# Issue order of the tensor engine in the attention and output phase, and which of the layer's paths is built

A Trainium2 kernel in Tile, reviewed for correctness before it was run.

## The reference

~~~python
import math
import jax, jax.numpy as jnp
from jax import lax
import numpy as np
D_MODEL = 1024
BATCH = 1
SEQ = 1024
DEPTH = 1
CHUNK = 64
Q_BLOCK = 128
D_MIX = D_MODEL
DIFF_HEADS = 4
DIFF_QK_DIM = 64
DIFF_V_DIM = 2 * DIFF_QK_DIM
DIFF_WIDTH = DIFF_HEADS * DIFF_V_DIM
MLA_HEADS = 4
MLA_Q_RANK = 256
MLA_KV_RANK = 128
MLA_NOPE_DIM = 128
MLA_ROPE_DIM = 64
MLA_QK_DIM = MLA_NOPE_DIM + MLA_ROPE_DIM
MLA_V_DIM = 128
MLA_WIDTH = MLA_HEADS * MLA_V_DIM
ROPE_THETA = 10000.0
REL_BUCKETS = 32
REL_MAX_DIST = 128
RMS_EPS = 1e-6
NEG_INF = -1e30
COL_DIFF_Q = DIFF_HEADS * 2 * DIFF_QK_DIM
COL_DIFF_K = DIFF_HEADS * 2 * DIFF_QK_DIM
COL_DIFF_V = DIFF_WIDTH
COL_MLA_CQ = MLA_Q_RANK
COL_MLA_CKV = MLA_KV_RANK
COL_MLA_KR = MLA_ROPE_DIM
COL_GATE = D_MIX
IN_COLS = COL_DIFF_Q + COL_DIFF_K + COL_DIFF_V + COL_MLA_CQ + COL_MLA_CKV + COL_MLA_KR + COL_GATE
kernel_name = "hybrid_diffattn_mla_parallel_heads"
def _rms_norm(x, g):
    xf = x.astype(jnp.float32)
    y = xf * lax.rsqrt(jnp.mean(xf * xf, axis=-1, keepdims=True) + RMS_EPS)
    return (y * g.astype(jnp.float32)).astype(x.dtype)
def _rope(x, cos, sin):
    x1, x2 = jnp.split(x, 2, axis=-1)
    return jnp.concatenate([x1 * cos - x2 * sin, x2 * cos + x1 * sin], axis=-1).astype(x.dtype)
def _t5_bucket(rel):
    nb = REL_BUCKETS // 2
    max_exact = nb // 2
    ret = jnp.where(rel > 0, nb, 0)
    n = jnp.abs(rel)
    nf = jnp.maximum(n, 1).astype(jnp.float32)
    large = max_exact + (jnp.log(nf / max_exact) / math.log(REL_MAX_DIST / max_exact)
                         * (nb - max_exact)).astype(jnp.int32)
    large = jnp.minimum(large, nb - 1)
    return ret + jnp.where(n < max_exact, n, large)
def setup_inputs(seed: int = 0) -> dict:
    key = jax.random.key(seed)
    ks = jax.random.split(key, 24)
    f32 = jnp.float32
    nrm = lambda k, shape, s: jax.random.normal(k, shape, f32) * s
    gain = lambda k, shape: 1.0 + 0.1 * jax.random.normal(k, shape, f32)
    x = jax.random.normal(ks[0], (BATCH, SEQ, D_MODEL), f32)
    c = jax.random.normal(ks[1], (BATCH, D_MODEL), f32)
    offset = jax.random.randint(ks[2], (BATCH, 1), 0, 1024, dtype=jnp.int32) * CHUNK
    positions = (offset + jnp.arange(SEQ, dtype=jnp.int32)[None, :]).astype(jnp.int32)
    return {
        "x": x,
        "c": c,
        "positions": positions,
        "rel_bias": nrm(ks[3], (REL_BUCKETS, DIFF_HEADS), 0.5),
        "ada_w": nrm(ks[4], (DEPTH, D_MODEL, 3 * D_MODEL), 0.5 * D_MODEL ** -0.5),
        "ada_b": nrm(ks[5], (DEPTH, 3 * D_MODEL), 0.02),
        "norm_g": gain(ks[6], (DEPTH, D_MODEL)),
        "w_in": nrm(ks[7], (DEPTH, D_MODEL, IN_COLS), D_MODEL ** -0.5),
        "diff_q_norm": gain(ks[8], (DEPTH, DIFF_QK_DIM)),
        "diff_k_norm": gain(ks[9], (DEPTH, DIFF_QK_DIM)),
        "diff_lambda": nrm(ks[10], (DEPTH, 4, DIFF_QK_DIM), 0.1),
        "diff_sub_norm": gain(ks[11], (DEPTH, DIFF_V_DIM)),
        "mla_q_a_norm": gain(ks[12], (DEPTH, MLA_Q_RANK)),
        "mla_kv_a_norm": gain(ks[13], (DEPTH, MLA_KV_RANK)),
        "w_uq": nrm(ks[14], (DEPTH, MLA_Q_RANK, MLA_HEADS * MLA_QK_DIM), MLA_Q_RANK ** -0.5),
        "w_uk": nrm(ks[15], (DEPTH, MLA_KV_RANK, MLA_HEADS * MLA_NOPE_DIM), MLA_KV_RANK ** -0.5),
        "w_uv": nrm(ks[16], (DEPTH, MLA_KV_RANK, MLA_HEADS * MLA_V_DIM), MLA_KV_RANK ** -0.5),
        "mla_q_norm": gain(ks[17], (DEPTH, MLA_QK_DIM)),
        "mla_k_norm": gain(ks[18], (DEPTH, MLA_QK_DIM)),
        "w_out": nrm(ks[19], (DEPTH, D_MIX, D_MODEL), D_MIX ** -0.5),
    }
def _layer(x, c, positions, rel_bias, layer_idx, ada_w, ada_b, norm_g, w_in,
           diff_q_norm, diff_k_norm, diff_lambda, diff_sub_norm,
           mla_q_a_norm, mla_kv_a_norm, w_uq, w_uk, w_uv, mla_q_norm, mla_k_norm, w_out):
    B, S, _ = x.shape
    mod = jax.nn.silu(c) @ ada_w + ada_b
    shift, scale, gate = jnp.split(mod, 3, axis=-1)
    h = _rms_norm(x, norm_g) * (1.0 + scale[:, None, :]) + shift[:, None, :]
    proj = h @ w_in
    cuts = np.cumsum([COL_DIFF_Q, COL_DIFF_K, COL_DIFF_V, COL_MLA_CQ, COL_MLA_CKV, COL_MLA_KR])
    dq, dk, dv, cq, ckv, kr, g = jnp.split(proj, [int(v) for v in cuts], axis=-1)
    dq = _rms_norm(dq.reshape(B, S, DIFF_HEADS, 2, DIFF_QK_DIM), diff_q_norm)
    dk = _rms_norm(dk.reshape(B, S, DIFF_HEADS, 2, DIFF_QK_DIM), diff_k_norm)
    dv = dv.reshape(B, S, DIFF_HEADS, DIFF_V_DIM)
    lam_init = 0.8 - 0.6 * math.exp(-0.3 * (layer_idx - 1))
    lam_f = diff_lambda.astype(jnp.float32)
    lam = (jnp.exp(jnp.sum(lam_f[0] * lam_f[1])) - jnp.exp(jnp.sum(lam_f[2] * lam_f[3]))
           + lam_init)
    half = MLA_ROPE_DIM // 2
    inv_freq = ROPE_THETA ** (-jnp.arange(half, dtype=jnp.float32) / half)
    ang = positions.astype(jnp.float32)[:, :, None] * inv_freq
    cos, sin = jnp.cos(ang), jnp.sin(ang)
    q_m = (_rms_norm(cq, mla_q_a_norm) @ w_uq).reshape(B, S, MLA_HEADS, MLA_QK_DIM)
    q_nope, q_pe = q_m[..., :MLA_NOPE_DIM], q_m[..., MLA_NOPE_DIM:]
    q_pe = _rope(q_pe, cos[:, :, None, :], sin[:, :, None, :])
    ckv_n = _rms_norm(ckv, mla_kv_a_norm)
    k_nope = (ckv_n @ w_uk).reshape(B, S, MLA_HEADS, MLA_NOPE_DIM)
    v_m = (ckv_n @ w_uv).reshape(B, S, MLA_HEADS, MLA_V_DIM)
    k_pe = jnp.broadcast_to(_rope(kr, cos, sin)[:, :, None, :], (B, S, MLA_HEADS, MLA_ROPE_DIM))
    q_m = _rms_norm(jnp.concatenate([q_nope, q_pe], axis=-1), mla_q_norm)
    k_m = _rms_norm(jnp.concatenate([k_nope, k_pe], axis=-1), mla_k_norm)
    key_chunk = positions // CHUNK
    diff_scale = DIFF_QK_DIM ** -0.5
    mla_scale = MLA_QK_DIM ** -0.5
    def attend_block(i):
        q0 = i * Q_BLOCK
        qpos = lax.dynamic_slice_in_dim(positions, q0, Q_BLOCK, axis=1)
        allowed = key_chunk[:, None, :] <= (qpos // CHUNK)[:, :, None]
        bucket = _t5_bucket(positions[:, None, :] - qpos[:, :, None])
        bias = jnp.transpose(rel_bias[bucket], (0, 3, 1, 2)).astype(jnp.float32)
        dq_b = lax.dynamic_slice_in_dim(dq, q0, Q_BLOCK, axis=1)
        logit_d = jnp.einsum('bqhcd,bkhcd->bchqk', dq_b, dk).astype(jnp.float32) * diff_scale
        logit_d = jnp.where(allowed[:, None, None], logit_d + bias[:, None], NEG_INF)
        p_d = jax.nn.softmax(logit_d, axis=-1)
        attn_d = p_d[:, 0] - lam * p_d[:, 1]
        o_d = jnp.einsum('bhqk,bkhd->bqhd', attn_d.astype(dv.dtype), dv)
        o_d = _rms_norm(o_d, diff_sub_norm) * (1.0 - lam_init)
        q_b = lax.dynamic_slice_in_dim(q_m, q0, Q_BLOCK, axis=1)
        logit_m = jnp.einsum('bqhd,bkhd->bhqk', q_b, k_m).astype(jnp.float32) * mla_scale
        logit_m = jnp.where(allowed[:, None], logit_m, NEG_INF)
        p_m = jax.nn.softmax(logit_m, axis=-1)
        o_m = jnp.einsum('bhqk,bkhd->bqhd', p_m.astype(v_m.dtype), v_m)
        return jnp.concatenate([o_d.reshape(B, Q_BLOCK, DIFF_WIDTH),
                                o_m.reshape(B, Q_BLOCK, MLA_WIDTH)], axis=-1)
    n_blocks = S // Q_BLOCK
    mixed = lax.map(attend_block, jnp.arange(n_blocks, dtype=jnp.int32))
    mixed = jnp.transpose(mixed, (1, 0, 2, 3)).reshape(B, S, D_MIX)
    out = (mixed * jax.nn.silu(g)) @ w_out
    return x + gate[:, None, :] * out
def reference(x, c, positions, rel_bias, ada_w, ada_b, norm_g, w_in, diff_q_norm, diff_k_norm,
              diff_lambda, diff_sub_norm, mla_q_a_norm, mla_kv_a_norm, w_uq, w_uk, w_uv,
              mla_q_norm, mla_k_norm, w_out):
    for l in range(DEPTH):
        x = _layer(x, c, positions, rel_bias, l + 1, ada_w[l], ada_b[l], norm_g[l], w_in[l],
                   diff_q_norm[l], diff_k_norm[l], diff_lambda[l], diff_sub_norm[l],
                   mla_q_a_norm[l], mla_kv_a_norm[l], w_uq[l], w_uk[l], w_uv[l],
                   mla_q_norm[l], mla_k_norm[l], w_out[l])
    return x
_drawn_inputs = setup_inputs
def setup_inputs(seed=0):
    import zlib
    import numpy as np
    out = dict(_drawn_inputs(seed))
    spreads = {}
    factors = {'rel_bias': 3.541,
     'ada_b': 5.018,
     'norm_g': 4.028,
     'diff_q_norm': 8.0,
     'diff_k_norm': 8.0,
     'diff_lambda': 8.0,
     'diff_sub_norm': 4.566,
     'mla_q_a_norm': 8.0,
     'mla_kv_a_norm': 8.0,
     'w_uq': 4.119,
     'w_uk': 4.461,
     'mla_q_norm': 8.0,
     'mla_k_norm': 8.0}
    for name, (base, spread) in spreads.items():
        noise = np.random.default_rng([zlib.crc32(name.encode()), seed]).standard_normal(out[name].shape)
        drawn = base * np.exp(spread * noise) if base else spread * noise
        out[name] = __import__('jax').numpy.asarray(drawn.astype(out[name].dtype))
    for name, factor in factors.items():
        out[name] = (out[name] * factor).astype(out[name].dtype)
    return out
~~~

## The kernel before

This version passed the check below.

Parts that the change does not touch are left out, as marked.

~~~python
import math
from contextlib import ExitStack
import concourse.bass as bass
import concourse.tile as tile
from concourse import mybir
from concourse.masks import make_identity
F32 = mybir.dt.float32
F32R = mybir.dt.float32r
I32 = mybir.dt.int32
AF = mybir.ActivationFunctionType
ALU = mybir.AluOpType
AX = mybir.AxisListType
PSUM = bass.MemoryType.PSUM
DRAM = bass.MemoryType.DRAM
P = 128
S = 1024
D = 1024
NT = S // P
KT = D // P
EPS = 1e-6
BIG = 2.0 ** 100
MAGIC = 12582912.0
THRESH = (1, 2, 3, 4, 5, 6, 7, 8, 12, 16, 23, 32, 46, 64, 91)
LAM_INIT = 0.8 - 0.6 * math.exp(-0.3 * 0)
CQ, CKV = 256, 128
COL_DQ, COL_DK, COL_DV, COL_MLA, COL_G = 0, 512, 1024, 1536, 1984
INV_2PI_LIMBS = 6
W1 = 7
MID = 4
BANKS = {"a": 2, "b": 3, "c": 2, "t": 1}
GMIN = -88.0
FIRST = "acactc"
FILL = (1, 1, 1, 1, 1, 1, 1, 1, 1, 1, 0, 0)
STAGES = {"st": 2, "mst": 3}
EVAC = 300
WRAW = 5
W_LONG, W_ALL = 3, 8
PARTIAL = 2
ORDER = (12, 13, 14, 16, 15, 17, 18, 19)
M0_LOAD = 10
BIAS_AT = 4
BIAS_BUFS = 2
GAINS = 4
class Fused:
# ... lines 45 to 50 left out
    def pool(self, ctx, name, bufs=1, **kw):
        return ctx.enter_context(self.tc.tile_pool(name=self.pre + name, bufs=bufs, **kw))
# ... lines 53 to 57 left out
    def rstd(self, out, ss, scale, pool, tag="rs"):
        a, v = self.nc.scalar.activation, self.nc.vector
        n = out.shape[1]
        x = pool.tile([P, 8], F32, name="rsx", tag=f"{tag}vx", bufs=6)[:, :n]
        t = pool.tile([P, 8], F32, name="rst", tag=f"{tag}vt", bufs=6)[:, :n]
# ... lines 63 to 73 left out
    def constants(self):
        nc, i = self.nc, self.i
        c = self.c = self.pool(self.ctx, "const")
        self.eps_t = c.tile([P, 1], F32, name="eps_t")
        nc.vector.memset(self.eps_t, EPS)
        self.ident_r, self.ones_r = (c.tile([P, P], F32R, name=n) for n in ("ident_r", "ones_r"))
# ... lines 80 to 91 left out
    def scratch(self, tag):
        return self.tmp.tile([P, 512], F32, name="scr", tag=tag, bufs=STAGES[tag])
# ... lines 94 to 102 left out
    def gain_products(self):
        nc, c, t = self.nc, self.c, self.gains
        v = nc.vector
        self.gd = c.tile([P, 64], F32, name="gd")
        self.gm = c.tile([P, 64], F32, name="gm")
        cols = c.tile([P, 6], F32, name="cols2")
        self.mqa, self.mkva, self.gsub, self.gmc = cols[:, 0:2], cols[:, 2:3], cols[:, 3:4], cols[:, 4:5]
        self.nlam = c.tile([P, 1], F32, name="nlam")
# ... lines 111 to 126 left out
    def rope_tables(self):
        nc, i, c = self.nc, self.i, self.c
        v = nc.vector
        self.cc = self.tmp.tile([P, NT, 64], F32, name="cc")
        self.sc = self.tmp.tile([P, NT, 64], F32, name="sc")
# ... lines 132 to 201 left out
    def prologue(self):
# ... lines 203 to 208 left out
        self.sg_d = spill.tile([8, P, S], F32, name="sg_d")
        self.gate_d = spill.tile([1, D], F32, name="gate_d")
        self.vec_d = spill.tile([2, 4, 512], F32, name="vec_d")
        self.bias_d = spill.tile([2, 4, P, 256], F32, name="bias_d")
        self.md_d = spill.tile([2, 4, P, S], F32, name="md_d")
        self.dk_d, self.dq_d = (spill.tile([8, P, S], F32, name=f"d{n}_d") for n in "kq")
        self.mkp_d, self.mqp_d = (spill.tile([4, P, S], F32, name=f"mp{n}_d") for n in "kq")
        self.mk_d, self.mq_d = (spill.tile([4, P, S], F32, name=f"m{n}_d") for n in "kq")
        self.dv_d, self.mv_d = (spill.tile([4, P, NT, P], F32, name=f"{n}v_d") for n in "dm")
        hp = self.pool(self.hctx, "h")
        xp = self.pool(xctx, "x", side="right")
        ident = xp.tile([P, P], F32, name="ident")
# ... lines 221 to 223 left out
        self.hTh = hp.tile([P, KT, S], F32R, name="hTh")
        xT = [[hp.tile([P, 512], F32, name="xTk", tag="hl", bufs=2 * KT) for _ in range(KT)] for _ in range(2)]
# ... lines 226 to 236 left out
        def load_x(s):
            xt = xp.tile([P, D], F32, name="xt", tag="xt", bufs=NT)
            nc.sync.dma_start(xt, x[:, s, :])
            xs.append(xt)
        def load_ada(k):
            t = xp.tile([P, KT, 2, P], F32, name="ada", tag="ada", bufs=4)
# ... lines 243 to 249 left out
        cols = c.tile([P, 24], F32, name="cols")
        rows = [xp.tile([n, P], F32, name=f"rows{n}") for n in (KT, 3 * KT)]
# ... lines 252 to 254 left out
        sc = self.silu_c = c.tile([P, KT], F32, name="silu_c")
        scz = xp.tile([P, KT, 32], F32, name="scz")
        v.memset(scz, 0.0)
        def silu_columns():
            c_col = c.tile([P, KT], F32, name="c_col")
# ... lines 260 to 265 left out
        ss = c.tile([P, NT], F32, name="ssx")
        rs = c.tile([P, NT], F32, name="rsx")
        self.ab = c.tile([P, KT, 2], F32, name="ab_mod")
        gs = {}
        def gemv(k):
            t = pt.tile([P, 512], F32, name="gv", tag="t", bufs=1)
# ... lines 272 to 274 left out
            gs[k] = xp.tile([P, 2, P], F32, name="gemv", tag="gemv", bufs=2)
            a.copy(gs[k].rearrange("p h n -> p (h n)"), t[:, 0:256])
        def modulation(k):
            g = gs.pop(k)
            m = pt.tile([P, 512], F32, name="mod", tag="t", bufs=1)
# ... lines 280 to 301 left out
        def bank_for(tag):
            return pt.tile([P, 512], F32, name="xT", tag=tag, bufs=BANKS[tag])
# ... lines 304 to 310 left out
        def modulated(b, k, src=None):
            h32 = xp.tile([P, 512], F32, name="h32", tag="h32", bufs=3)
# ... lines 313 to 316 left out
            self.hTl[b].append(hp.tile([P, 512], F32R, name="hTl", tag="hl", bufs=2 * KT))
            v.scalar_tensor_tensor(self.hTl[b][k], h32, shift, self.hTh[:, k, sl].bitcast(F32), op0=ALU.add, op1=ALU.subtract)
        acc = {}
        def step(k, tiles, between={}):
            n = unit[2]
            hi, lo = unit[0][k], unit[1][k]
            for m, s in enumerate(tiles):
                if m in between:
                    between[m]()
                if k == 0:
                    tag = "aaccbbb"[s]
                    acc[s] = pt.tile([P, 512], F32, name="u1", tag=tag, bufs=BANKS[tag])
# ... lines 329 to 347 left out
        E = mybir.EngineType
        junk = [xp.tile([P, D], F32, name="junk", tag=f"junk{x}") for x in range(2)]
        rows_r = xp.tile([P, 4, P], F32, name="rows_r")
        rbc = [xp.tile([P, 512], F32, name=f"rbc{b}") for b in range(2)]
# ... lines 352 to 444 left out
    def bank(self, tag, name):
        return self.pt.tile([P, 512], F32, name=name, tag=tag, bufs=BANKS[tag])
    def fetch_rows(self, col, k, n):
        w = self.i["w_in"][0].rearrange("(k p) n -> p k n", p=P)
        raw = self.wp.tile([P, 512], F32, name="wraw", tag="wraw", bufs=WRAW)[:, :n]
        self.nc.sync.dma_start(raw, w[:, k, col : col + n])
        return raw
    def weight_pair(self):
        pool, bufs = (self.wp, W_LONG) if self.wn % W_ALL < W_LONG else (self.w2, W_ALL - W_LONG)
        self.wn += 1
        return [pool.tile([P, 512], F32R, name=f"w{x}", tag=f"w{x}", bufs=bufs) for x in "hl"]
# ... lines 456 to 472 left out
    def evac_qk(self, ps, s, dst, gain):
        nc, v, tmp = self.nc, self.nc.vector, self.tmp
        sq = tmp.tile([P, 512], F32, name="sq", tag="sq", bufs=2)
        nc.scalar.activation(sq, ps, AF.Square)
        ss = tmp.tile([P, 8], F32, name="ss", tag="ss", bufs=6)
        v.tensor_reduce(ss, sq.rearrange("p (g n) -> p g n", g=8), axis=AX.X, op=ALU.add)
        r = tmp.tile([P, 8], F32, name="r", tag="r", bufs=6)
        self.rstd(r, ss, 1.0 / 64, tmp)
        x = tmp.tile([P, 8, 64], F32, name="xn", tag="xn", bufs=2)
# ... lines 482 to 484 left out
        xx = tmp.tile([P, 8, 2, 64], F32R, name="xx", tag="xx", bufs=2)
        nc.scalar.copy(xx[:, :, 0], x)
        v.tensor_tensor(xx[:, :, 1], x, xx[:, :, 0].bitcast(F32), op=ALU.subtract)
        def transpose():
            for b in range(2):
                t = self.pt.tile([P, 4, P], F32R, name="kt", tag="t", bufs=1)
# ... lines 491 to 494 left out
    def spill(self, dst, h0, s, t, a=True, scale=None, tag="st"):
        nc = self.nc
        st = self.tmp.tile([P, 4, P], F32, name="st", tag=tag, bufs=STAGES[tag])
# ... lines 498 to 505 left out
    def evac_v(self, t, s, dst, a):
        st = self.tmp.tile([P, 512], F32, name="vst", tag="vst", bufs=2)
# ... lines 508 to 512 left out
    def mla_evac(self, t, s):
        lat = self.lat[s] = self.tmp.tile([P, 448], F32, name="lat", tag="lat", bufs=NT)
# ... lines 515 to 518 left out
    def mla_latent(self, s):
        v, a, tmp, lat = self.nc.vector, self.nc.scalar, self.tmp, self.lat[s]
        sq = tmp.tile([P, 512], F32, name="sq", tag="sq", bufs=2)
        ss = tmp.tile([P, 8], F32, name="ss", tag="ss", bufs=6)
        r = tmp.tile([P, 8], F32, name="r", tag="r", bufs=6)
# ... lines 524 to 529 left out
    def mla_weights(self):
        nc, v, a, i, tmp = self.nc, self.nc.vector, self.nc.scalar, self.i, self.tmp
        def load(src, n, g, nm):
            hi = tmp.tile([P, n], F32R, name=f"{nm}h")
            lo = tmp.tile([P, n], F32R, name=f"{nm}l")
            w = n if n <= 512 else n // 2
            for c0 in range(0, n, w):
                sl = slice(c0, c0 + w)
                raw = self.wp.tile([P, 512], F32, name="wraw", tag="wraw", bufs=WRAW)[:, :w]
# ... lines 539 to 546 left out
    def rope(self, out, src, nh, s):
        g = self.nc.gpsimd
        t = self.tmp.tile([P, 4, 64], F32, name="rt", tag="rt", bufs=1)[:, :nh, :]
# ... lines 550 to 558 left out
    def mla_tile(self, s):
        nc, v, a, tmp, pt = self.nc, self.nc.vector, self.nc.scalar, self.tmp, self.pt
        lat = self.lat.pop(s)
        kpe = tmp.tile([P, 1, 64], F32, name="kpe", tag="kpe", bufs=1)
        self.rope(kpe, lat[:, 384:448].unsqueeze(1), 1, s)
        kps = tmp.tile([P, 1], F32, name="kps", tag="kps", bufs=4)
        sq = tmp.tile([P, 512], F32, name="sq", tag="msq", bufs=2)
        a.activation(sq[:, 0:64], kpe[:, 0, :], AF.Square, accum_out=kps)
        nc.gpsimd.tensor_tensor(kpe[:, 0, :], kpe[:, 0, :], self.gm, op=ALU.mult)
        t = pt.tile([P, 3, P], F32, name="ct", tag="b", bufs=3)
        for j in range(3):
            nc.tensor.transpose(t[:, j, :], lat[:, j * P : j * P + P], self.ident)
        ch = tmp.tile([P, 3, P], F32R, name="ch", tag="ch", bufs=1)
        cl = tmp.tile([P, 3, P], F32R, name="cl", tag="cl", bufs=1)
# ... lines 573 to 575 left out
        kn = pt.tile([P, 4, P], F32, name="kn", tag="b", bufs=3)
        self.mm3(kn.rearrange("p h n -> p (h n)"), ch[:, 2], cl[:, 2], *self.wk, True, True)
        ksq = tmp.tile([P, 4, P], F32, name="ksq", tag="msq", bufs=2)
        a.activation(ksq, kn, AF.Square)
        kss = tmp.tile([P, 4], F32, name="kss", tag="kss", bufs=4)
        v.tensor_reduce(kss, ksq, axis=AX.X, op=ALU.add)
        v.tensor_scalar(kss, kss, kps[:, 0:1], None, op0=ALU.add)
        kr = tmp.tile([P, 4], F32, name="krs", tag="krs", bufs=4)
        self.rstd(kr, kss, 1.0 / 192, tmp, "mrs")
        kf = tmp.tile([P, 4, P], F32, name="kf", tag="kf", bufs=1)
        v.tensor_tensor(kf, kn, kr.unsqueeze(2).to_broadcast([P, 4, P]), op=ALU.mult)
        kp = tmp.tile([P, 4, 64], F32, name="kp", tag="kp", bufs=1)
# ... lines 588 to 590 left out
        kk = tmp.tile([P, 4, 2, 64], F32R, name="kk", tag="kk", bufs=1)
        self.split(kk[:, :, 0], kk[:, :, 1], kp)
        vv = pt.tile([P, 512], F32, name="vv", tag="b", bufs=3)
        self.mm3(vv, ch[:, 2], cl[:, 2], *self.wv, True, True)
        self.evac_v(vv, s, self.mv_d, True)
        qn = tmp.tile([P, 4, P], F32, name="qn", tag="qn", bufs=1)
        qp = tmp.tile([P, 4, 64], F32, name="qp", tag="qp", bufs=1)
        for b in range(2):
            qq = pt.tile([P, 2, 192], F32, name="qu", tag="b", bufs=3)
# ... lines 600 to 603 left out
            qsq = tmp.tile([P, 2, 192], F32, name="qsq", tag="msq", bufs=2)
            a.activation(qsq, qq, AF.Square)
            qss = tmp.tile([P, 2], F32, name="qss", tag="qss", bufs=4)
            v.tensor_reduce(qss, qsq, axis=AX.X, op=ALU.add)
            qr = tmp.tile([P, 2], F32, name="qrs", tag="qrs", bufs=4)
# ... lines 609 to 613 left out
        qk = tmp.tile([P, 4, 2, 64], F32R, name="qk", tag="qk", bufs=1)
        self.split(qk[:, :, 0], qk[:, :, 1], qp)
        yield
        for dst, src, gain in ((self.mk_d, kf, self.gmc[:, 0:1]), (self.mq_d, qn, None)):
            t = pt.tile([P, 4, P], F32, name="kqt", tag="b", bufs=3)
# ... lines 619 to 622 left out
        for dst, src in ((self.mkp_d, kk), (self.mqp_d, qk)):
            t = pt.tile([P, 4, P], F32R, name="kqp", tag="b", bufs=3)
# ... lines 625 to 667 left out
    def gate_weights(self, h):
# ... lines 669 to 672 left out
        for b in range(2):
            raw = self.wp.tile([P, 4, P], F32, name="wraw", tag="wraw", bufs=WRAW)
# ... lines 675 to 681 left out
    def gate_tile(self, unit, h, q, tag):
# ... lines 683 to 689 left out
        st = self.wp.tile([P, 512], F32, name="sgt", tag="wraw", bufs=WRAW)
# ... lines 691 to 696 left out
    def output_gate(self):
# ... lines 698 to 700 left out
        for q in range(2):
            cs = slice(2 * D + q * 512, 2 * D + q * 512 + 512)
            g = self.tmp.tile([P, 512], F32, name="gsum", tag="gsum", bufs=2)
# ... lines 704 to 706 left out
            for k in range(KT):
                t = self.wp.tile([P, 512], F32, name="adag", tag="wraw", bufs=WRAW)
# ... lines 709 to 718 left out
    def bias_steps(self):
# ... lines 720 to 722 left out
        tile = lambda: tmp.tile([P, 512], F32, name="bias", tag="bias", bufs=BIAS_BUFS)
        small = lambda n, dt=F32: tmp.tile([n, P], dt, name="small", tag="small", bufs=6)
# ... lines 725 to 757 left out
    def load_split(self, src, hi, lo, pool=None, eng=None):
        pool, tag = (pool, "oraw") if pool else (self.m0, "raw")
        raw = pool.tile([P, 512], F32, name="raw", tag=tag, bufs=2)
# ... lines 761 to 763 left out
    def load_v(self, pool, tag, src):
        n = src.shape[1]
        vh, vl = (pool.tile([P, n, P], F32R, name=f"v{x}", tag=tag, bufs=2) for x in "hl")
# ... lines 767 to 770 left out
    def diff_operands(self, h):
# ... lines 772 to 774 left out
        if not self.general:
            b = dp.tile([P, 2, 256], F32, name="bias", tag="bias", bufs=2)
# ... lines 777 to 780 left out
        for half in range(2):
            q = dp.tile([P, 2, 2, 512], F32, name=f"dq{half}", tag="dq", bufs=2)
# ... lines 783 to 785 left out
            if half == 0:
                for c in range(2):
                    k = dp.tile([P, S], F32, name=f"dk{c}", tag="dk", bufs=4)
# ... lines 789 to 791 left out
    def mla_operands(self, h, half):
# ... lines 793 to 795 left out
        kh, kl = (pool.tile([P, 512], F32R, name=f"mk{x}", tag="mk", bufs=3) for x in "hl")
        kp = pool.tile([P, 512], F32, name="mkp", tag="mk", bufs=3)
        q = pool.tile([P, 2, 512], F32R, name="mq", tag="mq", bufs=2)
        qp = pool.tile([P, 2, 512], F32, name="mqp", tag="mq", bufs=2)
# ... lines 800 to 849 left out
    def ptile(self, c, pr, klen):
        if self.general:
            t = self.dp.tile([P, S], F32, name=f"p{c}", tag=f"p{c}", bufs=2 - c)
        elif c:
            t = self.dp.tile([P, S], F32, name="p1", tag="p1", bufs=2)
        else:
            t = self.dp.tile([P, (pr % 2 + 3) * 256], F32, name="p0", tag=f"p0_{pr % 2}", bufs=2)
        return t[:, :klen]
    def mla_ptile(self, pr, klen):
        if self.general:
            t = self.mp.tile([P, S], F32, name="p0", tag="p0", bufs=2)
        else:
            t = (self.mp if pr > 1 else self.m0).tile([P, (pr + 1) * 256], F32, name="p0", tag=f"p0_{pr}", bufs=2)
        return t[:, :klen]
    def general_tile(self, row, i, pool):
        if not self.general:
            return None
        t = pool.tile([P, S], F32, name="gt", tag="gt", bufs=1)
        self.nc.sync.dma_start(t, self.gen_d[row, i])
        return t
    def output(self, pr, ptiles, vals, done):
# ... lines 871 to 877 left out
        for b in range(nkb // 2):
            t = self.bank("a", "pt")
            if b == nkb // 2 - 1 and not self.general:
                order = [None, (2 * b + 1, 1), (2 * b, 0), (2 * b, 1)]
                h, l = self.last
                lo = P
                out[2 * b + 1] = (h[:, 0:256], l[:, 0:256])
                out[2 * b] = (h[:, 256:512], l[:, 256:512])
            else:
                order = [(2 * b, 0), (2 * b, 1), (2 * b + 1, 0), (2 * b + 1, 1)]
                h = self.ap.tile([P, 512], F32R, name="pTh", tag="pTh", bufs=3)
                l = self.ap.tile([P, 512], F32R, name="pTl", tag="pTl", bufs=3)
                lo = 0
                out[2 * b] = (h[:, 0:256], l[:, 0:256])
                out[2 * b + 1] = (h[:, 256:512], l[:, 256:512])
            for j, e in enumerate(order):
                if e is not None:
                    nc.tensor.transpose(t[:, j * P : j * P + P], ptiles[e[1]][:, e[0] * P : e[0] * P + P], self.ident)
# ... lines 896 to 906 left out
    def diff_probs(self, opnd, h, pr, ptiles):
        nc, v, ap = self.nc, self.nc.vector, self.ap
        kT, qT, bias = opnd
        for j in range(2):
            i = 2 * pr + j
            klen = S if self.general else (i + 1) * P
            mx = ap.tile([P, 2], F32, name="mx", tag="mx", bufs=6)
            sm = ap.tile([P, 2], F32, name="sm", tag="sm", bufs=6)
# ... lines 915 to 929 left out
    def diff_done(self, acc, h, pr):
        o = self.dp.tile([P, 256], F32, name="o", tag="o", bufs=3)
        self.nc.scalar.copy(o, acc)
        hi = self.dp.tile([P, 256], F32R, name="sqd", tag="sqd", bufs=2)
        lo = self.dp.tile([P, 256], F32R, name="sql", tag="sql", bufs=1)
        self.nc.scalar.activation(hi, o, AF.Square)
        g = self.nc.gpsimd
        sq = self.dp.tile([P, 256], F32, name="sq", tag="sq", bufs=1)
# ... lines 938 to 940 left out
    def diff_norm(self, h, pr, o, hi, lo):
        nc, v, a = self.nc, self.nc.vector, self.nc.scalar
        sl = slice(pr * 256, pr * 256 + 256)
        sg = self.dp.tile([P, 256], F32, name="sgs", tag="sgs", bufs=1)
# ... lines 945 to 958 left out
    def mla_probs(self, opnd, h, pr, ptiles):
        nc, v, ap = self.nc, self.nc.vector, self.ap
        for j in range(2):
            i = 2 * pr + j
            klen = S if self.general else (i + 1) * P
            mx = ap.tile([P, 2], F32, name="mx", tag="mx", bufs=6)
            sm = ap.tile([P, 2], F32, name="sm", tag="sm", bufs=6)
# ... lines 966 to 979 left out
    def mixing(self):
        nc, v, a, i = self.nc, self.nc.vector, self.nc.scalar, self.i
        ap = self.ap = self.pool(self.rctx, "att", side="right")
        dctx = ExitStack()
        self.m0 = self.pool(self.rctx, "mla0", side="right")
        dp = self.dp = self.pool(dctx, "diff", side="right")
        units = {0: self.gate_weights(0)}
        zf = dp.tile([P, 256], F32, name="zf", tag="sqd", bufs=2)[:, 0:P]
        v.memset(zf, 0.0)
        self.last = tuple(ap.tile([P, 512], F32R, name=f"last{x}") for x in "hl")
        for t in self.last:
            v.tensor_copy(t[:, 0:P], zf)
        opnds = {("d", 0): self.diff_operands(0)}
        vals = {"d": self.load_v(dp, "dv", self.dv_d[0])}
        gates = [(h, q) for h in range(8) for q in range(2)]
        todo = [(s, q) for q in range(2) for s in (6, 7, 4, 5, 2, 3, 0, 1)]
        outs = list(todo)
        wo, mixed, res = {}, {}, {}
        x, y = (t[0].rearrange("(t p) n -> p t n", p=P) for t in (i["x"], self.out))
        self.sg = {}
        def gate(tag="t"):
            h, q = gates.pop(0)
            if q == 0 and h < 7:
                units[h + 1] = self.gate_weights(h + 1)
            yield from self.gate_tile(units[h], h, q, tag)
        def load_sg(h):
            self.sg[h] = (rp if h else mp).tile([P, S], F32, name=f"sg{h}")
            nc.sync.dma_start(self.sg[h], self.sg_d[4 + h])
        def pair(pool, tag, n, bufs):
            return tuple(pool.tile([P, n], F32R, name=f"{tag}{x}", tag=tag, bufs=bufs) for x in "hl")
        def load_wout(j, q):
            wo[j, q] = pair(rp if q else mp, "wo", 512, 8)
            self.load_split(i["w_out"][0][j * P : j * P + P, q * 512 : q * 512 + 512], *wo[j, q], pool=mp)
        def products(acc, s, q, heads, first, last, cols=slice(0, 512)):
            sl = slice(s * P, s * P + P)
            for j in heads:
                (oh, ol), (wh, wl) = mixed[j], wo[j, q]
                self.mm3(acc[:, cols], oh[:, sl], ol[:, sl], wh[:, cols], wl[:, cols], j == first, j == last)
        def partial():
            if todo:
                s, q = todo.pop(0)
                acc = self.bank("t", "o")
                for j in range(4):
                    products(acc, s, q, [j], 0, 3)
                    yield
                sl = slice(q * 512, q * 512 + 512)
                res[s, q] = rp.tile([P, 512], F32, name=f"res{s}{q}")
                v.tensor_tensor(res[s, q], acc, og[:, sl], op=ALU.mult)
        def add_input(s, q):
            t = self.m0.tile([P, 512], F32, name="x", tag="raw", bufs=2)
            nc.sync.dma_start(t, x[:, s, q * 512 : q * 512 + 512])
            nc.gpsimd.tensor_tensor(res[s, q], res[s, q], t, op=ALU.add)
        def finish(acc, s, q, cols=slice(0, 512)):
            sl = slice(q * 512 + cols.start, q * 512 + cols.stop)
            t = rp.tile([P, 512], F32, name="yt", tag="yt", bufs=2)[:, cols]
            r = res[s, q][:, cols]
            v.tensor_tensor(t, acc[:, cols], og[:, sl], op=ALU.mult)
            v.tensor_tensor(r, t, r, op=ALU.add)
            nc.sync.dma_start(y[:, s, sl], r)
        def split_mixed(h, sl):
            hi, lo = mixed[4 + h]
            a.copy(hi[:, sl], self.sg[h][:, sl])
            v.tensor_tensor(lo[:, sl], self.sg[h][:, sl], hi[:, sl].bitcast(F32), op=ALU.subtract)
        steps = [(k, h, pr) for k in "dm" for h in range(4) for pr in range(4)]
        steps[-4:] = steps[:-5:-1]
        if not self.general:
            steps[12:20] = [steps[n] for n in ORDER]
        last_d = max(n for n, s in enumerate(steps) if s[0] == "d")
        first_m = min(n for n, s in enumerate(steps) if s[0] == "m")
        pending, order = [], ExitStack()
        self.norm = None
        def weave(*streams):
            parts = []
            for x, st in enumerate(streams):
                pieces = max(st[0], 1)
                parts += [((y + 0.5) / pieces, x) for y in range(pieces)]
            for _, x in sorted(parts):
                next(streams[x][1], None)
            for st in streams:
                for _ in st[1]:
                    pass
        def result(k, h, pr, p):
            yield from (self.diff_out if k == "d" else self.mla_out)(vals[k], h, pr, p)
            if pr == (0 if k == "m" and h == 3 else 3) and h < 3:
                if k == "d":
                    vals[k] = self.load_v(dp, "dv", self.dv_d[h + 1])
                else:
                    vals[k] = self.mla_values(h + 1, 0) + self.mla_values(h + 1, 1)
                    load_sg(h + 1)
            if k == "m" and h == 3:
                split_mixed(3, slice(pr * 256, pr * 256 + 256))
        def outputs(norm, todo):
            if norm is not None:
                norm()
                yield
            for p in todo:
                yield from result(*p)
        def chain(gens):
            for g in gens:
                yield from g
        for n in range(len(steps) + 2):
            if n == M0_LOAD:
                with self.tc.issue_after(self.last_load.ins):
                    opnds["m", 0] = [self.mla_operands(0, 0)]
                    vals["m"] = self.mla_values(0, 0)
            if n == 12:
                self.wctx.close()
                self.hctx.close()
                mp = self.mp = self.pool(self.rctx, "mla")
                opnds["m", 0].append(self.mla_operands(0, 1))
                vals["m"] += self.mla_values(0, 1)
                load_sg(0)
            streams = []
            if n == 0:
                for tag in FIRST:
                    for _ in gate(tag):
                        pass
                if not self.general:
                    pass
            if n == len(steps):
                order.close()
            if n < len(steps):
                k, h, pr = steps[n]
                if (k, h) not in opnds:
                    opnds[k, h] = self.diff_operands(h) if k == "d" else [self.mla_operands(h, x) for x in range(2)]
                p = []
                pending.append((k, h, pr, p))
                wide = 2 if self.general or pr > 1 else 1
                streams.append((2 * wide * (2 if k == "d" else 1), (self.diff_probs if k == "d" else self.mla_probs)(opnds[k, h], h, pr, p)))
            if n == 15:
                og = mp.tile([P, D], F32, name="gate")
                nc.sync.dma_start(og, self.gate_d.to_broadcast([P, D]))
                for j in range(4):
                    load_wout(j, 0)
            lag = 0 if self.general or n >= len(steps) else 1 if n < first_m else 2
            ready = [pending.pop(0) for _ in range(max(len(pending) - lag, 0))]
            norm, self.norm = self.norm, None
            if self.general:
                weave(*streams)
                streams = []
            streams.append((sum(NT if self.general else 2 * x[2] + 2 for x in ready) + (norm is not None), outputs(norm, ready)))
            fill, more = [], False
            if n < 12:
                fill = [gate() for _ in range(FILL[n])]
            elif "r" in vals and todo:
                fill = [partial() for _ in range(PARTIAL)]
                more = True
            streams.append((len(fill) * (4 if more else KT), chain(fill)))
            weave(*streams)
            if n == 0 and self.flag is not None:
                position_flag(nc, i, self.flag, dp.tile([P, 512], F32, name="pos", tag="p1", bufs=2), self.bank("c", "pf"), self.ones)
            if norm is not None and n > last_d and self.norm is None and all(p[0] == "m" for p in pending) and "r" not in vals:
                vals["r"] = True
                dctx.close()
                rp = self.pool(self.rctx, "res", side="right")
                raw = [[rp.tile([P, S], F32, name="mixd", tag="mix", bufs=8) for _ in range(2)] for _ in range(4)]
                for ts in (slice(768, 1024), slice(256, 768), slice(0, 256),):
                    for j in range(4):
                        for m in range(2):
                            nc.sync.dma_start(raw[j][m][:, ts], self.md_d[m, j][:, ts])
                for j in range(4):
                    mixed[j] = [t.bitcast(F32R) for t in raw[j]]
                for j in range(4):
                    load_wout(j, 1)
            if more:
                if len(todo) in (0, 8):
                    for j in range(4):
                        load_wout(4 + j, 0 if todo else 1)
                if not todo:
                    for j in range(4):
                        mixed[4 + j] = pair(rp, "mix", S, 8)
            if 28 <= n < 32:
                for s, q in outs[4 * n - 112 : 4 * n - 108]:
                    add_input(s, q)
            if n == 29:
                for j in range(3):
                    split_mixed(j, slice(0, S))
        tags = ["b", "b", "b", "t", "a", "a", "c", "c"]
        groups = [(g, q) for q in range(2) for g in ((6, 7, 4, 5), (2, 3, 0, 1))]
        for n, (g, q) in enumerate(groups):
            accs = [self.bank(tags[(4 * n + m) % 8], "o") for m in range(4)]
            if n == 0:
                for h in range(4):
                    for s, acc in zip(g, accs):
                        products(acc, s, q, [4 + h], 4, 7)
            for s, acc in zip(g, accs):
                last = n == 3 and s == g[-1]
                for cols in (slice(0, 256), slice(256, 512)) if last else (slice(0, 512),):
                    if last and cols.start:
                        acc = self.bank(tags[0], "o")
                    if n:
                        products(acc, s, q, range(4, 8), 4, 7, cols)
                    finish(acc, s, q, cols)
        self.rctx.close()
        self.pctx.close()
    def general_tiles(self):
        nc, v, i = self.nc, self.nc.vector, self.i
        dctx = self.ctx
        dp = self.pool(dctx, "gd", space=DRAM)
        self.gen_d = dp.tile([5, NT, P, S], F32, name="gen_d")
        with ExitStack() as ctx:
            tp = self.pool(ctx, "gen")
            pos = i["positions"]
            ki = tp.tile([P, S], I32, name="ki")
            nc.sync.dma_start(ki, pos.to_broadcast([P, S]))
            qi = tp.tile([P, NT], I32, name="qi")
            nc.sync.dma_start(qi, pos.rearrange("o (t p) -> p (o t)", p=P))
            rb = tp.tile([P, P], F32, name="rb")
            nc.sync.dma_start(rb, i["rel_bias"].rearrange("b h -> (b h)").unsqueeze(0).to_broadcast([P, P]))
            def limbs(src, shape, nm):
                out = []
                for j, (sh, msk) in enumerate(((12, None), (None, 4095), (6, 63))):
                    t = tp.tile(shape, I32, name=f"{nm}t", tag=f"{nm}t")
                    if sh is not None:
                        v.tensor_scalar(t, src, sh, None, op0=ALU.arith_shift_right)
                        if msk is not None:
                            v.tensor_scalar(t, t, msk, None, op0=ALU.bitwise_and)
                    else:
                        v.tensor_scalar(t, src, msk, None, op0=ALU.bitwise_and)
                    f = tp.tile(shape, F32, name=f"{nm}{j}")
                    v.tensor_copy(f, t)
                    out.append(f)
                return out
            kh, kl, kc = limbs(ki, [P, S], "k")
            qh, ql, qc = limbs(qi, [P, NT], "q")
            for t in range(NT):
                dh = tp.tile([P, S], F32, name="dh", tag="dh", bufs=2)
                rel = tp.tile([P, S], F32, name="rel", tag="rel", bufs=2)
                v.tensor_scalar(dh, kh, qh[:, t : t + 1], None, op0=ALU.subtract)
                v.tensor_scalar(rel, kc, qc[:, t : t + 1], None, op0=ALU.subtract)
                mask = tp.tile([P, S], F32, name="mask", tag="mask", bufs=2)
                v.scalar_tensor_tensor(mask, dh, 64.0, rel, op0=ALU.mult, op1=ALU.add)
                v.tensor_scalar(mask, mask, 0.0, BIG, op0=ALU.is_gt, op1=ALU.mult)
                nc.sync.dma_start(self.gen_d[4, t], mask)
                v.tensor_scalar(rel, kl, ql[:, t : t + 1], None, op0=ALU.subtract)
                v.scalar_tensor_tensor(rel, dh, 4096.0, rel, op0=ALU.mult, op1=ALU.add)
                n = tp.tile([P, S], F32, name="n", tag="n", bufs=2)
                v.scalar_tensor_tensor(n, rel, -1.0, rel, op0=ALU.mult, op1=ALU.max)
                bk = tp.tile([P, S], F32, name="bk", tag="bk", bufs=2)
                v.tensor_scalar(bk, rel, 0.0, 16.0, op0=ALU.is_gt, op1=ALU.mult)
                for th in THRESH:
                    v.scalar_tensor_tensor(bk, n, float(th), bk, op0=ALU.is_ge, op1=ALU.add)
                for h in range(4):
                    b = tp.tile([P, S], F32, name="b", tag="b", bufs=2)
                    for k in range(32):
                        if k == 16:
                            continue
                        one = tp.tile([P, S], F32, name="one", tag="one", bufs=2)
                        v.tensor_scalar(one, bk, float(k), rb[:, 4 * k + h : 4 * k + h + 1], op0=ALU.is_equal, op1=ALU.mult)
                        if k == 0:
                            v.tensor_tensor(b, mask, one, op=ALU.subtract)
                        else:
                            v.tensor_tensor(b, b, one, op=ALU.subtract)
                    nc.sync.dma_start(self.gen_d[h, t], b)
    def run(self):
        self.constants()
        if self.general:
            self.general_tiles()
        self.prologue()
        self.projections()
        self.mixing()
def position_flag(nc, ins, flag, tile, ps, ones):
    v = nc.vector
    used = 0
    def part(n, dtype=F32):
        nonlocal used
        used += n
        return tile[:, used - n : used].bitcast(dtype)
    posi = part(NT, I32)
    nc.gpsimd.dma_start(posi, ins["positions"].rearrange("o (t p) -> p (o t)", p=P))
    p0i = part(1, I32)
    nc.gpsimd.dma_start(p0i, ins["positions"][0:1, 0:1].to_broadcast([P, 1]))
    pos = part(NT)
    p0 = part(1)
    v.tensor_copy(pos, posi)
    v.tensor_copy(p0, p0i)
    ii = part(NT, I32)
    nc.gpsimd.iota(ii, pattern=[[P, NT]], base=0, channel_multiplier=1)
    fi = part(NT)
    v.tensor_copy(fi, ii)
    bad = part(NT + 3)
    v.tensor_scalar(pos, pos, p0[:, 0:1], None, op0=ALU.subtract)
    v.tensor_tensor(bad[:, 0:NT], pos, fi, op=ALU.not_equal)
    v.tensor_scalar(bad[:, NT : NT + 1], p0, 0.0, None, op0=ALU.is_lt)
    v.tensor_scalar(bad[:, NT + 1 : NT + 2], p0, 131072.0, None, op0=ALU.is_gt)
    q = part(1)
    r = part(1)
    v.tensor_scalar(q, p0, 1.0 / 64, None, op0=ALU.mult)
    v.tensor_scalar(r, q, MAGIC, None, op0=ALU.add)
    v.tensor_scalar(r, r, -MAGIC, None, op0=ALU.add)
    v.tensor_tensor(bad[:, NT + 2 : NT + 3], q, r, op=ALU.not_equal)
    tot = part(1)
    v.tensor_reduce(tot, bad, axis=AX.X, op=ALU.add)
    nc.tensor.matmul(ps[:, 0:1], ones, tot, start=True, stop=True)
    f = part(1)[0:1]
    v.tensor_scalar(f, ps[0:1, 0:1], 0.0, None, op0=ALU.is_gt)
    v.tensor_copy(flag, f)
def hybrid_layer(tc, ins, out, mode="both"):
    with ExitStack() as ctx:
        nc = tc.nc
        flag = ctx.enter_context(tc.tile_pool(name="flag", bufs=1)).tile([1, 1], I32, name="flag") if mode == "both" else None
        if mode in ("both", "fast"):
            with ExitStack() as c1:
                Fused(c1, tc, ins, out, False, "f_", flag).run()
        if mode == "general":
            with ExitStack() as c1:
                Fused(c1, tc, ins, out, True, "g_").run()
        if mode == "both":
            r = nc.values_load(flag[0:1, 0:1], min_val=0, max_val=1)
            with tc.If(r > 0):
                with ExitStack() as c2:
                    Fused(c2, tc, ins, out, True, "g_").run()
_INS = [
    "x", "c", "positions", "rel_bias", "ada_w", "ada_b", "norm_g", "w_in", "diff_q_norm", "diff_k_norm", "diff_lambda",
    "diff_sub_norm", "mla_q_a_norm", "mla_kv_a_norm", "w_uq", "w_uk", "w_uv", "mla_q_norm", "mla_k_norm", "w_out",
]
def _constants():
    import numpy as np
    cst = np.zeros((P, 704), np.float32)
    for j in range(511):
        rel = j - 255
        n = abs(rel)
        b = sum(n >= t for t in THRESH) + (16 if rel > 0 else 0)
        cst[b, j] -= 1.0
        cst[15, j] += 1.0
    cst[np.arange(P), 512 + P - 1 - np.arange(P)] = 1.0
    cst[:, 640:672] = (10000.0 ** (-np.arange(32) / 32.0)).astype(np.float32)
    return cst
def kernel(**inputs):
    import numpy as _np
    import concourse.bacc as _bacc
    from concourse.bass_utils import run_bass_kernel_spmd as _run
    nc = _bacc.Bacc("TRN2", target_bir_lowering=False, num_devices=1)
    arrays, args = {}, {}
    for name in _INS:
        a = _np.ascontiguousarray(inputs[name])
        arrays[f"in_{name}_dram"] = a
        args[name] = nc.dram_tensor(f"in_{name}_dram", a.shape, mybir.dt.from_np(a.dtype), kind="ExternalInput").ap()
    a = _constants()
    arrays["in_cst_dram"] = a
    args["cst"] = nc.dram_tensor("in_cst_dram", a.shape, F32, kind="ExternalInput").ap()
    out = nc.dram_tensor("out_0_dram", (1, S, D), F32, kind="ExternalOutput").ap()
    with tile.TileContext(nc, schedule_with_timeline_sim=True) as tc:
        hybrid_layer(tc, args, out)
    r = _run(nc, [arrays], core_ids=[0])
    return r.results[0]["out_0_dram"]
~~~

## The change

The change holds the tensor engine to the order in which the code weaves logits, transposes, value products, gate projections and partial output products. The order applies from the first attention step until the step loop begins to drain, while the other engines stay with the automatic scheduler. It also builds only the fast path for consecutive, chunk-aligned positions, so the position flag, the conditional block and the general recomputation are left out of the program.

~~~diff
--- before.py
+++ after.py
@@ -1094,9 +1094,9 @@
                 for tag in FIRST:
                     for _ in gate(tag):
                         pass
                 if not self.general:
-                    pass
+                    order.enter_context(self.tc.manual_schedule(engines={mybir.EngineType.PE}))
             if n == len(steps):
                 order.close()
             if n < len(steps):
                 k, h, pr = steps[n]
@@ -1319,7 +1319,7 @@
     arrays["in_cst_dram"] = a
     args["cst"] = nc.dram_tensor("in_cst_dram", a.shape, F32, kind="ExternalInput").ap()
     out = nc.dram_tensor("out_0_dram", (1, S, D), F32, kind="ExternalOutput").ap()
     with tile.TileContext(nc, schedule_with_timeline_sim=True) as tc:
-        hybrid_layer(tc, args, out)
+        hybrid_layer(tc, args, out, "fast")
     r = _run(nc, [arrays], core_ids=[0])
     return r.results[0]["out_0_dram"]
~~~

## The check

The check is the build for the chip, then a run in the instruction-level simulator with its race detector on. The run must end, and the outputs must be finite and agree with the reference within bounds. The ways it can end:

A. it passes
B. a data race: two accesses to the same memory (SBUF, PSUM or DRAM) that nothing orders, a PSUM bank conflict among them
C. a semaphore race: a wait that different increments can meet, or an increment or clear that is not ordered with a wait and can change what the wait sees
D. deadlock or hang: instructions wait on each other for ever, whether the build finds the cycle, the simulator stops, or the run times out
E. NaN or inf turns up in an output or on the way
F. wrong values: finite, but they differ from the reference by more than the check allows
G. a read of memory that was never written or still holds another tile's data, or an access out of bounds
H. the build refuses the kernel: no space, an operand or instruction that the hardware rules do not allow, or a check of the builder such as low-precision accumulation
I. the chip stops the program with an error

## The review, before the run

**Fast mode.** `flag` becomes `None`, so `if n == 0 and self.flag is not None` skips `position_flag`, and neither `values_load` nor `tc.If` is emitted. The general call already runs without a flag, so the constructor accepts that. The inputs have `positions = offset + arange` with offset = 64·m and m ≤ 1023. The largest start is 65472, below the 131072 limit, and every start is a multiple of 64. The flag would have been 0, so the fast result was already the one returned.

**What the manual order can break.** Data dependencies and their waits are unchanged. A fixed PE order can add a deadlock where code order writes a new tile in a slot while a later PE instruction, or work that waits for one, still uses the old tile. Each stream that `weave` interleaves has to be checked for that.

- Bank `t` (1 buffer): gates hold it over eight pieces, but `chain(fill)` runs them one after another. FIRST issues 6 gates before the order opens and FILL sums to 10, which makes 16 = `len(gates)`. `partial()` takes `t` only once `"r" in vals`, after step 12, and its two instances are chained as well.
- Bank `a` (2 buffers): `output` fills it with transposes. In the visible code only that stream uses it during the steps.
- `p0_{pr % 2}` (2 buffers each): with lag 1, step n writes while step n-1 is read. Around the lag change, step 14 (d3, pr 2) and step 16 (d3, pr 3) are the two live diff steps, because step 13 was consumed at n=14.
- `p0_{pr}` for MLA (2 buffers per pr): the reversed tail puts pr 3 of heads 2 and 3 at n=27 and n=28. Head 1's was at n=23 and is finished.
- `dv` (2 buffers) and `dq` (2 buffers) each hold one head. `load_v(dp, "dv", self.dv_d[h + 1])` comes after the last product of head h. `diff_operands(h)` runs before the head's first step and after all earlier probs.
- `sqd` and `sql`: `norm()` runs first in the outputs stream, before the next `diff_done` rewrites them.
- Pool changes: at n=12 all gates are finished before `hctx` closes. `dctx.close()` requires every pending entry to be `m` and no outstanding norm, which happens at n=19.
- `wo` (8 buffers, four hi/lo pairs): partials run 2 per step over n=20..27. `len(todo)` reaches 8 after n=23 and 0 after n=27, so both reloads follow the last reader. `mixed[4+j]` exists before n=29.
- `order.close()` at n=32 comes before the drain and the final groups, and the loop reaches 33, so it is always executed.

**PSUM values.** The Trainium skill's PSUM page says a group's first matmul clears the written bits of the whole bank over its quadrants. Gates and partials build each group in a whole-bank tile, and same-bank accesses keep their tracked order. Weaving across different banks does not mix groups. Arithmetic and dtypes are untouched.

**Least trust.** The bank used inside `diff_norm` is not shown. At n=2 the outputs stream has 4+1 pieces, so the norm falls at 0.5/5 = 0.1, while the gate's first piece falls at 0.5/8 = 0.0625. If the norm used bank `t`, its write would be queued behind an unfinished gate that needs later PE instructions, and the build would find a cycle. The bank split (`b` for three buffers, `a` for transposes, `c` for two, `t` for fill) suggests that it does not. The existing `order = ExitStack()` and `order.close()` show that the loop was laid out for such a region. The hidden parts of `output` and the probs must also read each bank before requesting one more than the tag holds.

A fixed order may stall PE on operand loads, but a stall ends.

Chances: A 0.81, B 0.03, C 0.01, D 0.10, E 0.005, F 0.02, G 0.01, H 0.01, I 0.005.

Forecast: A

## The result

The version deadlocked.

~~~text
DeadlockException: Deadlock detected!
Tile p0_7387 (needed by I-7388, InstMemset from kernel.py::813) is waiting for a slot of tag 'p0_3' of pool 'f_mla' (bufs=2); all of that tag's slots are held by p0_7215, p0_7268.
Tile lg_7440 (needed by I-7441, InstMatmult from kernel.py::827) is waiting for a slot of tag 'b' of pool 'f_ps0' (bufs=3); all of that tag's slots are held by lg_7389, lg_7396, lg_7433.
Tile o_7989 (needed by I-8038, InstMatmult from kernel.py::55) is waiting for a slot of tag 't' of pool 'f_ps0' (bufs=1); all of that tag's slots are held by o_7853.
Tile vh_7579 (needed by I-7583, InstTensorCopy from kernel.py::762) is waiting for a slot of tag 'mv' of pool 'f_mla0' (bufs=2); all of that tag's slots are held by vh_7105, vl_7106.
Tile x_7593 (needed by I-7594, InstDMACopy from kernel.py::1030) is waiting for a slot of tag 'raw' of pool 'f_mla0' (bufs=2); all of that tag's slots are held by raw_7581, raw_7587.
Tile vh_7585 (needed by I-7589, InstTensorCopy from kernel.py::762) is waiting for a slot of tag 'mv' of pool 'f_mla' (bufs=2); all of that tag's slots are held by vh_7111, vl_7112.
If the tiles on a line above must be live at the same time, raise bufs= for their tag or give some of them another tag.
  line 1322, in kernel: with tile.TileContext(nc, schedule_with_timeline_sim=True) as tc:
~~~

## The repair

A later version passed the same check. Against the failing version:

~~~diff
--- before.py
+++ after.py
@@ -1040,19 +1040,19 @@
             hi, lo = mixed[4 + h]
             a.copy(hi[:, sl], self.sg[h][:, sl])
             v.tensor_tensor(lo[:, sl], self.sg[h][:, sl], hi[:, sl].bitcast(F32), op=ALU.subtract)
         steps = [(k, h, pr) for k in "dm" for h in range(4) for pr in range(4)]
         steps[-4:] = steps[:-5:-1]
         if not self.general:
             steps[12:20] = [steps[n] for n in ORDER]
         last_d = max(n for n, s in enumerate(steps) if s[0] == "d")
         first_m = min(n for n, s in enumerate(steps) if s[0] == "m")
-        pending, order = [], ExitStack()
+        pending = []
         self.norm = None
         def weave(*streams):
             parts = []
             for x, st in enumerate(streams):
                 pieces = max(st[0], 1)
                 parts += [((y + 0.5) / pieces, x) for y in range(pieces)]
             for _, x in sorted(parts):
                 next(streams[x][1], None)
             for st in streams:
@@ -1088,22 +1088,18 @@
                 mp = self.mp = self.pool(self.rctx, "mla")
                 opnds["m", 0].append(self.mla_operands(0, 1))
                 vals["m"] += self.mla_values(0, 1)
                 load_sg(0)
             streams = []
             if n == 0:
                 for tag in FIRST:
                     for _ in gate(tag):
                         pass
-                if not self.general:
-                    order.enter_context(self.tc.manual_schedule(engines={mybir.EngineType.PE}))
-            if n == len(steps):
-                order.close()
             if n < len(steps):
                 k, h, pr = steps[n]
                 if (k, h) not in opnds:
                     opnds[k, h] = self.diff_operands(h) if k == "d" else [self.mla_operands(h, x) for x in range(2)]
                 p = []
                 pending.append((k, h, pr, p))
                 wide = 2 if self.general or pr > 1 else 1
                 streams.append((2 * wide * (2 if k == "d" else 1), (self.diff_probs if k == "d" else self.mla_probs)(opnds[k, h], h, pr, p)))
             if n == 15:
@@ -1314,12 +1310,12 @@
     for name in _INS:
         a = _np.ascontiguousarray(inputs[name])
         arrays[f"in_{name}_dram"] = a
         args[name] = nc.dram_tensor(f"in_{name}_dram", a.shape, mybir.dt.from_np(a.dtype), kind="ExternalInput").ap()
     a = _constants()
     arrays["in_cst_dram"] = a
     args["cst"] = nc.dram_tensor("in_cst_dram", a.shape, F32, kind="ExternalInput").ap()
     out = nc.dram_tensor("out_0_dram", (1, S, D), F32, kind="ExternalOutput").ap()
     with tile.TileContext(nc, schedule_with_timeline_sim=True) as tc:
-        hybrid_layer(tc, args, out, "fast")
+        hybrid_layer(tc, args, out)
     r = _run(nc, [arrays], core_ids=[0])
     return r.results[0]["out_0_dram"]
~~~

## Which parts matter

Each of these was run through the same check:

- only the part of the repair at lines 1097 to 1100 (from `if not self.general:`) of the failing version: passed the check
- only the part of the repair at lines 1323 to 1323 (from `hybrid_layer(tc, args, out, "fast")`) of the failing version: deadlocked, as before

## Why

The fault is the region opened by `order.enter_context(self.tc.manual_schedule(engines={mybir.EngineType.PE}))`. It fixes PE to code order until `order.close()` at n = 32. Near the end of the step loop, code order asks PE to do something that only later PE work can make possible.

**Which trips.** After `steps[-4:] = steps[:-5:-1]`, step 27 is (m, head 2, pr 3) and step 28 is (m, head 3, pr 3). Both use tag `p0_3` with `bufs=2`. `output` reads `ptiles[e[1]]` with second index 0 and 1, so one step makes two probability tiles and fills the tag alone. From n = 15 `lag` is 2, so the transposes and value products of step 27 are issued at n = 29. The probs of step 28 are issued at n = 28.

**Tying the numbers.** `x_7593` comes from `add_input`, which runs only at n = 28 to 31. It follows the head value loads `vh_7579` and `vh_7585`. Within those trips only the result of step 27, at n = 29, loads values. Their holders `vh_7105` and `vh_7111` are head 2's values, loaded at n = 25 with the result of step 23. Between those two points `p0_3` is written only at n = 27 and n = 28. So `p0_7215` and `p0_7268` are the two tiles of step 27, and `p0_7387` is the first tile of step 28.

**The cycle.**
- In code order the holders 7215 and 7268 come first, and the waiter 7387 is next. It needs step 27's transposes, which stand at n = 29.
- Step 28 is woven as `2 * wide` = 4 pieces. Its rows of 896 and 1024 columns need two 512-column banks each. Tag `b` has three slots. `lg_7389`, `lg_7396` and `lg_7433` hold them, and `lg_7440` is the fourth.
- The held logits banks are not released, which fits their evacuation going into the missing `p0` tiles. The lines that do this are left out.
- The matmul into `lg_7440` stands before step 27's transposes on PE. With PE in code order those transposes cannot pass it, so `p0_3` is never freed.

The other lines of the message are consequences. `vh_7579` and `vh_7585` wait for head 2's last value products, also at n = 29. `x_7593` waits for `raw` tiles that feed those loads. `o_7989` waits for `o_7853`. Tag `t` occurs once in `tags` and the partials, which also use it, end at n = 27, so these are the fourth accumulators of final groups 2 and 0.

**Other trips.** Other MLA steps that share a tag are at least three trips apart: pr 2 at 26 and 29, pr 1 at 25 and 30, pr 3 at 19, 23 and 27. Their results are issued in time. Only 27 and 28 are adjacent.

**The repair.** Removing the region lets the scheduler issue step 27's ready transposes before the fourth logits matmul. That part alone passed. It truly removes the cycle, but it gives up the fixed PE order. Removing the `order` stack is tidying. Going back from `"fast"` to the default has nothing to do with the fault: alone it still deadlocked, and the passing partial run kept `"fast"`.

Some ways to try while keeping the manual order, none of them run, are four buffers for `p0_3`, issuing step 27's transposes ahead of step 28's logits (a lag of 1 at n = 28 would only weave them together), or a tail that puts two pr 3 steps at least three trips apart. Whether SBUF has room for more buffers, and whether another cycle would follow, is not settled.

## On a chip

The build stops with the exception on leaving the `TileContext`, so no program reaches a chip. If PE were given this order with these slot waits, it would hang there too: the Trainium skill's page "TensorE: Matmul & The Clock Gate" says matmuls start and complete in program order, and "Debugging Trainium Hangs" lists unsatisfiable waits as a cause of hangs. That is an inference, not a run.

## The review in hindsight

The review listed the right hazard class and stood at the right place, but closed it with a wrong count: "`p0_{pr}` for MLA (2 buffers per pr): the reversed tail puts pr 3 of heads 2 and 3 at n=27 and n=28. Head 1's was at n=23 and is finished." This assumes one tile per step. The visible `ptiles[e[1]]` with indices 0 and 1, and `for j in range(2):` in `mla_probs`, show two. Step 27 therefore fills the tag.

It also left out the lag on this line. With `lag` 2, step 27 is consumed at n = 29, one trip after step 28 wants the slots.

It then treated the PSUM banks by themselves: the hidden parts "must also read each bank before requesting one more than the tag holds". Whether a bank is read can depend on an SBUF slot. Four pieces for pr 3, against at most three buffers for any bank tag, were a hint of it; that the logits use tag `b` is shown only by the message.

Least trust went to `diff_norm`, which has no part in the reported cycle. The reasoning on the `"fast"` path was right: with it kept and the region removed, the check passed.

## What to carry to other kernels

When a change pins an engine to code order, recount every ring of buffers that this engine frees, in tiles per step rather than steps, and add the software-pipeline lag before saying a slot is free. Look first at places where the step order is irregular, such as a reversed tail, because two neighbours may then share a tag. Follow chains across memories: a PSUM bank can stay held because the SBUF tile meant to receive it has no slot. A kernel that builds under the automatic scheduler may depend on its reordering.
